# Rework of the routing prologue, the norm statistics and the last expert item of the MoE layer, with added PE warm-up matmuls

A Trainium2 kernel in raw Bass, reviewed for correctness before it was run.

## The reference

~~~python
import jax, jax.numpy as jnp
from jax import lax
import numpy as np
D_MODEL = 1024
BATCH = 1
SEQ = 256
DEPTH = 2
CONV_CH = 512
CONV_K = 3
GLA_HEADS = 4
GLA_DK = 64
GLA_DV = 128
GLA_KW = GLA_HEADS * GLA_DK
GLA_VW = GLA_HEADS * GLA_DV
GLA_RANK = 16
GLA_TAU = 16.0
GLA_CHUNK = 64
N_BRANCH = 2
IN_SIZES = (CONV_CH, CONV_CH, CONV_CH, GLA_KW, GLA_KW, GLA_VW, GLA_VW, GLA_RANK, D_MODEL, D_MODEL)
IN_COLS = 3 * CONV_CH + 2 * GLA_KW + 2 * GLA_VW + GLA_RANK + 2 * D_MODEL
D_FF = 2816
N_EXPERTS = 8
TOP_K = 2
D_FF_EXPERT = 3584
N_DENSE = (DEPTH + 1) // 2
N_MOE = DEPTH // 2
EPS = 1e-6
kernel_name = "hybrid_conv_gla_moe_block"
def rmsnorm(x, g):
    xf = x.astype(jnp.float32)
    y = xf * lax.rsqrt(jnp.mean(xf * xf, axis=-1, keepdims=True) + EPS)
    return (y * g.astype(jnp.float32)).astype(x.dtype)
def short_conv(u, w):
    c = u.shape[-1]
    return lax.conv_general_dilated(u, w.astype(u.dtype)[:, None, :], window_strides=(1,),
                                    padding=[(CONV_K - 1, 0)],
                                    dimension_numbers=("NWC", "WIO", "NWC"),
                                    feature_group_count=c)
def gla(q, k, v, log_a):
    bn, t, h, dk = q.shape
    dv = v.shape[-1]
    L = GLA_CHUNK
    n = t // L
    def to_chunks(z):
        return z.astype(jnp.float32).reshape(bn, n, L, h, z.shape[-1]).transpose(1, 0, 3, 2, 4)
    qc, kc, vc, gc = (to_chunks(z) for z in (q * (dk ** -0.5), k, v, log_a))
    causal = jnp.tril(jnp.ones((L, L), dtype=bool))
    def step(S, inp):
        q_, k_, v_, g_ = inp
        b = jnp.cumsum(g_, axis=-2)
        o_inter = jnp.einsum("bhlk,bhkv->bhlv", q_ * jnp.exp(b), S)
        diff = b[:, :, :, None, :] - b[:, :, None, :, :]
        decay = jnp.exp(jnp.where(causal[:, :, None], diff, -jnp.inf))
        scores = jnp.einsum("bhik,bhjk,bhijk->bhij", q_, k_, decay)
        o = o_inter + jnp.einsum("bhij,bhjv->bhiv", scores, v_)
        b_last = b[:, :, -1:, :]
        S = jnp.exp(b_last[:, :, 0, :])[..., None] * S + jnp.einsum(
            "bhjk,bhjv->bhkv", k_ * jnp.exp(b_last - b), v_)
        return S, o
    S0 = jnp.zeros((bn, h, dk, dv), jnp.float32)
    _, o = lax.scan(step, S0, (qc, kc, vc, gc))
    return o.transpose(1, 0, 3, 2, 4).reshape(bn, t, h, dv)
def token_mixer(hn, w_in, w_a2, b_a, conv_w, gla_norm_g, w_branch, w_out):
    bn, t, _ = hn.shape
    p = hn @ w_in
    idx, acc = [], 0
    for s in IN_SIZES[:-1]:
        acc += s
        idx.append(acc)
    xc, gb_c, gc_c, q, k, v, g_out, a_low, gate_a, gate_b = jnp.split(p, idx, axis=-1)
    y_a = gb_c * short_conv(gc_c * xc, conv_w)
    log_a = jax.nn.log_sigmoid((a_low @ w_a2 + b_a).astype(jnp.float32)) / GLA_TAU
    o = gla(q.reshape(bn, t, GLA_HEADS, GLA_DK), k.reshape(bn, t, GLA_HEADS, GLA_DK),
            v.reshape(bn, t, GLA_HEADS, GLA_DV), log_a.reshape(bn, t, GLA_HEADS, GLA_DK))
    o = rmsnorm(o, gla_norm_g).astype(hn.dtype).reshape(bn, t, GLA_VW)
    y_b = o * jax.nn.silu(g_out)
    ya_d = y_a @ w_branch[0]
    yb_d = y_b @ w_branch[1]
    merged = jax.nn.sigmoid(gate_a) * ya_d + jax.nn.sigmoid(gate_b) * yb_d
    return merged @ w_out
def swiglu(h, w_gate, w_up, w_down):
    return (jax.nn.silu(h @ w_gate) * (h @ w_up)) @ w_down
def moe(h, w_router, w_gate, w_up, w_down):
    logits = (h @ w_router).astype(jnp.float32)
    top_l, top_i = lax.top_k(logits, TOP_K)
    top_w = jax.nn.softmax(top_l, axis=-1)
    gates = jnp.sum(jax.nn.one_hot(top_i, N_EXPERTS, dtype=jnp.float32) * top_w[..., None],
                    axis=-2).astype(h.dtype)
    y = jnp.zeros_like(h)
    for e in range(N_EXPERTS):
        y = y + gates[..., e:e + 1] * swiglu(h, w_gate[e], w_up[e], w_down[e])
    return y
def setup_inputs(seed: int = 0) -> dict:
    key = jax.random.key(seed)
    ks = jax.random.split(key, 24)
    f32 = jnp.float32
    def nrm(k, shape, fan_in):
        return jax.random.normal(k, shape, f32) * (fan_in ** -0.5)
    def gain(k, shape):
        return 1.0 + 0.02 * jax.random.normal(k, shape, f32)
    return {
        "x": jax.random.normal(ks[0], (BATCH, SEQ, D_MODEL), f32),
        "ln1_g": gain(ks[1], (DEPTH, D_MODEL)),
        "w_in": nrm(ks[2], (DEPTH, D_MODEL, IN_COLS), D_MODEL),
        "w_a2": nrm(ks[3], (DEPTH, GLA_RANK, GLA_KW), GLA_RANK),
        "b_a": 0.1 * jax.random.normal(ks[4], (DEPTH, GLA_KW), f32),
        "conv_w": nrm(ks[5], (DEPTH, CONV_K, CONV_CH), CONV_K),
        "gla_norm_g": gain(ks[6], (DEPTH, GLA_DV)),
        "w_branch": nrm(ks[7], (DEPTH, N_BRANCH, CONV_CH, D_MODEL), CONV_CH),
        "w_out": nrm(ks[8], (DEPTH, D_MODEL, D_MODEL), D_MODEL),
        "ln2_g": gain(ks[9], (DEPTH, D_MODEL)),
        "ffn_w_gate": nrm(ks[10], (N_DENSE, D_MODEL, D_FF), D_MODEL),
        "ffn_w_up": nrm(ks[11], (N_DENSE, D_MODEL, D_FF), D_MODEL),
        "ffn_w_down": nrm(ks[12], (N_DENSE, D_FF, D_MODEL), D_FF),
        "w_router": nrm(ks[13], (N_MOE, D_MODEL, N_EXPERTS), D_MODEL),
        "moe_w_gate": nrm(ks[14], (N_MOE, N_EXPERTS, D_MODEL, D_FF_EXPERT), D_MODEL),
        "moe_w_up": nrm(ks[15], (N_MOE, N_EXPERTS, D_MODEL, D_FF_EXPERT), D_MODEL),
        "moe_w_down": nrm(ks[16], (N_MOE, N_EXPERTS, D_FF_EXPERT, D_MODEL), D_FF_EXPERT),
        "final_g": gain(ks[17], (D_MODEL,)),
    }
def reference(x, ln1_g, w_in, w_a2, b_a, conv_w, gla_norm_g, w_branch, w_out, ln2_g,
              ffn_w_gate, ffn_w_up, ffn_w_down, w_router, moe_w_gate, moe_w_up, moe_w_down,
              final_g):
    for l in range(DEPTH):
        x = x + token_mixer(rmsnorm(x, ln1_g[l]), w_in[l], w_a2[l], b_a[l], conv_w[l],
                            gla_norm_g[l], w_branch[l], w_out[l])
        h = rmsnorm(x, ln2_g[l])
        j = l // 2
        if l % 2 == 0:
            x = x + swiglu(h, ffn_w_gate[j], ffn_w_up[j], ffn_w_down[j])
        else:
            x = x + moe(h, w_router[j], moe_w_gate[j], moe_w_up[j], moe_w_down[j])
    return rmsnorm(x, final_g)
_drawn_inputs = setup_inputs
def setup_inputs(seed=0):
    import zlib
    import numpy as np
    out = dict(_drawn_inputs(seed))
    spreads = {}
    factors = {}
    for name, (base, spread) in spreads.items():
        noise = np.random.default_rng([zlib.crc32(name.encode()), seed]).standard_normal(out[name].shape)
        drawn = base * np.exp(spread * noise) if base else spread * noise
        out[name] = __import__('jax').numpy.asarray(drawn.astype(out[name].dtype))
    for name, factor in factors.items():
        out[name] = (out[name] * factor).astype(out[name].dtype)
    return out
~~~

## The kernel before

This version passed the check below.

Parts that the change does not touch are left out, as marked.

~~~python
from contextlib import ExitStack
import numpy as np
import concourse.bass as bass
from concourse import mybir
F32 = mybir.dt.float32
F32R = mybir.dt.float32r
I32 = mybir.dt.int32
ALU = mybir.AluOpType
ACT = mybir.ActivationFunctionType
AX = mybir.AxisListType
P = 128
D = 1024
SEQ = 256
TB = SEQ // P
KT = D // P
DEPTH = 2
CONV = 512
CB = CONV // P
TAPS = 3
HEADS = 4
DK = 64
DV = 128
KW = HEADS * DK
VW = HEADS * DV
HP = HEADS // 2
RANK = 16
TAU = 16.0
L = 64
NCH = SEQ // L
FF = 2816
NE = 8
TOPK = 2
FFE = 3584
EPS = 1e-6
LEVELS = [32, 16, 8, 4, 2, 1]
NL = len(LEVELS)
CHUNK = 2048
PIECE = CHUNK // 2
R = 6
R2 = 2 * R
H = 6
C_X, C_GB, C_GC = 0, CONV, 2 * CONV
C_Q = 3 * CONV
C_K = C_Q + KW
C_V = C_K + KW
C_GO = C_V + VW
C_AL = C_GO + VW
C_GA = C_AL + RANK
C_GBR = C_GA + D
WIN = ([("q", C_Q), ("k", C_K), ("v0", C_V), ("v1", C_V + 256), ("xc0", C_X), ("xc1", C_X + 256),
# ... lines 51 to 53 left out
MIX_CHUNKS = 1 + len(WIN) + 4 + 4
MIX_PIECES = 2 * MIX_CHUNKS
UNIT_NAMES = (["alow"] + [w[0] for w in WIN] + [f"ya{n}" for n in range(4)] + [f"yb{n}" for n in range(4)]
              + [f"wo{n}" for n in range(4)])
UNIT = {name: n for n, name in enumerate(UNIT_NAMES)}
UNIT_PIECES = {"alow": 2, **{w[0]: 4 + 2 * n for n, w in enumerate(WIN)}, "ya0": 44, "ya1": 44, "ya2": 46, "ya3": 46,
               "yb0": 48, "yb1": 48, "yb2": 50, "yb3": 50, "wo0": 56, "wo1": 56, "wo2": 58, "wo3": 58}
N_TURNED = 10
STEPS = FF // 256
FFN_PIECES = 6 * STEPS
ESTEPS = FFE // 512
ITEM_CHUNKS = 6 * ESTEPS
ITEM_PIECES = 2 * ITEM_CHUNKS
SLOTS = 128
EXTRA = (SEQ * TOPK) // (SLOTS + 1)
MAX_ITEMS = NE + EXTRA
MIX_BASE = [0, MIX_PIECES + FFN_PIECES]
FFN_BASE = MIX_PIECES
MOE_BASE = 2 * MIX_PIECES + FFN_PIECES
assert H == 6 and R == 6 and (ITEM_CHUNKS % R, ITEM_PIECES % H, ITEM_CHUNKS // R % 2) == (0, 0, 1)
K_ID, K_PW = 0, 128
K_BASE = K_PW + HEADS
K_TRI, K_ONE, K_IOTA, K_RESET = (K_BASE + P * n for n in range(4))
K_LVL = K_RESET + SEQ
K_REV = K_LVL + (NL + 1) * L
K_EID = K_REV + NE
K_END = K_EID + NE
# ... lines 81 to 96 left out
def trunk(nc, x_d, ln1_d, w_in_d, w_a2_d, small_d, gla_g_d, w_br_d, w_out_d, ln2_d, fg_d, fu_d, fd_d,
          w_r_d, eg_d, eu_d, ed_d, fin_d, const_d, out_d):
    with ExitStack() as ctx:
        def sb(name, shape, dt=F32):
            return ctx.enter_context(nc.sbuf_tensor(name, shape, dt))
        def sem(name):
            return ctx.enter_context(nc.semaphore(name))
        bank = [ctx.enter_context(nc.psum_tensor(f"bank{n}", [P, 512], F32)) for n in range(8)]
        WORK = 16904
# ... lines 106 to 155 left out
        KEPT = WORK - 4096
# ... lines 157 to 225 left out
        NORM_TURNED = [N_TURNED * (n // 2) + 6 * (n % 2) for n in range(4)]
        GATHER = (7, 0, 1, 7)
# ... lines 228 to 233 left out
        def _(sp):
# ... lines 235 to 251 left out
            load(0, rows(w_in_d[0], 0, KT, C_AL, 256))
            sp.dma_start(const[:, K_BASE:K_END], const_d[:, K_BASE:K_END]).then_inc(params_in, 16)
            sp.dma_start(small[:, :, :], small_d.rearrange("l p n -> p l n")).then_inc(params_in, 16)
            sp.dma_start(wa2[:, :, :], w_a2_d.rearrange("l r n -> r l n")).then_inc(params_in, 16)
# ... lines 256 to 291 left out
            def load_slot(n, i, src, r=0):
                count = ITEM_CHUNKS * i + 6 * r + c + n
                sp.wait_ge(lo_done, 2 * (count - R2) + 2)
                sp.wait_ge(raw_in[(c + n) % R], 16 * (ITEM_CHUNKS // R * i + r + (c + n) // R))
                slot = ring_half(n, i, r) * R + (c + n) % R
                sp.dma_start(raw(slot).rearrange("p (k n) -> p k n", k=src.shape[1]), src
                             ).then_inc(raw_in[(c + n) % R], 16)
            def load_item(e, i):
                def gate_up(w, half, col):
                    w = w[0].rearrange("e (k p) n -> e p k n", p=P)[bass.ds(e, 1), :, 4 * half:4 * half + 4, col]
                    return w.rearrange("m p k n -> (m p) k n")
                def down(first):
                    w = ed_d[0].rearrange("e (k p) n -> e p k n", p=P)[bass.ds(e, 1), :, first]
                    return w.rearrange("m p k n -> (m p) k n")
# ... lines 306 to 324 left out
            for n in range(2 * TB):
                t, cols = n // 2, slice(512 * (n % 2), 512 * (n % 2) + 512)
                sp.wait_ge(hn_done, 4 * 4 + n + 1)
                sp.dma_start(out_d[0, t * P:(t + 1) * P, cols], hn[:, t, cols]).then_inc(stored, 16)
            sp.wait_ge(stored, 16 * 2 * TB)
        @block.scalar
        def _(act):
            cur = [0]
            chain = [0]
            def step(ins):
                chain[0] += 1
                ins.then_inc(act_step, 1)
                act.wait_ge(act_step, chain[0])
            def split(q, turn=None, used=None, slot=None):
# ... lines 339 to 346 left out
                nc.scalar.copy(w_hi[:, q % H, :], src).then_inc(hi_done, 1)
            def until(q):
                while cur[0] < q:
                    n = cur[0]
# ... lines 351 to 371 left out
            for l in range(DEPTH):
                base = MIX_BASE[l]
                def after(chunk, base=base):
                    until(base + 2 * chunk + 2 + H)
                if l == 0:
# ... lines 377 to 449 left out
                if l == 0:
# ... lines 451 to 459 left out
                    with act.Fori(0, (STEPS - 1) // 2) as r:
                        for s in range(2):
                            first = q0 + 4 + 6 * s
                            def loop_split(lo, hi, first=first):
                                for n in range(lo, hi):
                                    q = first + H + n
                                    split(q, turn=16 * r + 16 * (q // 2 // R + 1), used=12 * r + q - H + 1)
                            loop_split(0, 2)
                            act.wait_ge(piece_used, 12 * r + first + 2)
                            nc.scalar.activation(sg[:, :], bank[0][:, :], ACT.Silu).then_inc(sg_done, 1)
                            loop_split(2, 4)
# ... lines 471 to 475 left out
                    until(q0 + FFN_PIECES + H - 2)
            nc.scalar.copy(hn_hi[:, :, :], hn[:, :, :]).then_inc(hn_h, 1)
            act.wait_ge(dif_done, 1)
            nc.scalar.activation(rt[:, 64:66], rt[:, 66:68], ACT.Exp).then_inc(pex_done, 1)
            def gather_copies(count):
                for m in range(2):
                    act.wait_ge(gather_full, count + m)
                    nc.scalar.copy(ex_hi[:, 4 * m:4 * m + 4, :],
                                   bank[GATHER[m]][:, :].rearrange("p (k s) -> p k s", k=4)).then_inc(gh_done, 1)
            def output_split(count):
                act.wait_ge(piece_used, count)
                for m in range(2):
                    nc.scalar.copy(ys_hi[:, 512 * m:512 * m + 512], bank[4 + m][:, :]).then_inc(ey_h, 1)
# ... lines 489 to 494 left out
            with act.Fori(0, n_items) as i:
# ... lines 496 to 508 left out
                act.wait_ge(piece_used, ITEM_PIECES * i + q0 + 4)
                nc.scalar.activation(sg[:, :], bank[0][:, :], ACT.Silu).then_inc(esg_done, 1)
                item_split(8, 12)
                act.wait_ge(pt_full, i + 1)
                nc.scalar.copy(perm_t, bank[7][:, 0:SEQ]).then_inc(pt_done, 1)
                with act.Fori(0, ESTEPS - 1) as r:
                    item_split(12, 14, r)
                    act.wait_ge(t_full, ESTEPS * i + r + 1)
                    nc.scalar.copy(eh_hi[:, :, :], bank[6][:, :].rearrange("p (k s) -> p k s", k=4)).then_inc(eh_h, 1)
                    item_split(14, 16, r)
                    act.wait_ge(piece_used, ITEM_PIECES * i + 12 * r + q0 + 12)
                    nc.scalar.activation(sg[:, :], bank[0][:, :], ACT.Silu).then_inc(esg_done, 1)
                    item_split(16, 24, r)
                act.wait_ge(t_full, ESTEPS * i + ESTEPS)
                nc.scalar.copy(eh_hi[:, :, :], bank[6][:, :].rearrange("p (k s) -> p k s", k=4)).then_inc(eh_h, 1)
                gather_copies(4 * i + 5)
            output_split(ITEM_PIECES * n_items + q0)
            norm_squares(4, range(4), 4 * n_items)
        @block.vector
        def _(dve):
            cur = [0]
            chain = [0]
            def step(ins):
                chain[0] += 1
                ins.then_inc(dve_step, 1)
                dve.wait_ge(dve_step, chain[0])
            def split(q, done=None, slot=None):
                dve.wait_ge(hi_done, q + 1 if done is None else done)
                src = raw(slot_of(q // 2) if slot is None else slot, q % 2 * PIECE, PIECE)
                nc.vector.tensor_tensor(w_lo[:, q % H, :], src, w_hi[:, q % H, :].bitcast(F32),
                                        ALU.subtract).then_inc(lo_done, 1)
            def until(q):
                while cur[0] < q:
                    n = cur[0]
                    split(n)
                    cur[0] += 1
            def full(l, name):
                dve.wait_ge(piece_used, MIX_BASE[l] + UNIT_PIECES[name])
                return bank[UNIT[name] % 4]
            def norm(n, add, between=None):
                def mean_square(t):
                    dve.wait_ge(sq_done, 4 * n + 2 * t + 1)
                    nc.vector.tensor_scalar(ms[:, t:t + 1], ss[:, 2 * t:2 * t + 1], 1.0 / D, EPS, ALU.mult, ALU.add
                                            ).then_inc(sq_half, 1)
                    dve.wait_ge(sq_half, 2 * n + t + 1)
                    dve.wait_ge(sq_done, 4 * n + 2 * t + 2)
                    nc.vector.scalar_tensor_tensor(out=ms[:, t:t + 1], in0=ss[:, 2 * t + 1:2 * t + 2], scalar=1.0 / D,
                                                   in1=ms[:, t:t + 1], op0=ALU.mult, op1=ALU.add).then_inc(ms_done, 1)
                def scaled(p):
                    t, cols = p // 2, slice(512 * (p % 2), 512 * (p % 2) + 512)
                    if p % 2 == 0:
                        dve.wait_ge(rs_done, 2 * n + t + 1)
                    if p == 0:
                        dve.wait_ge(gain_in, 16 * (n + 1))
                    nc.vector.scalar_tensor_tensor(out=hn[:, t, cols], in0=x[:, t, cols], scalar=rs[:, t:t + 1],
                                                   in1=gain[:, cols], op0=ALU.mult, op1=ALU.mult
                                                   ).then_inc(hn_done, 1)
                add(0)
                add(1)
                mean_square(0)
                if between is not None:
                    between()
                add(2)
                add(3)
                scaled(0)
                mean_square(1)
                for p in range(1, 4):
                    scaled(p)
            def norm_transposed(n, parts):
                for m in parts:
                    dve.wait_ge(th_done, 4 * n + m + 1)
                    nc.vector.tensor_tensor(xt_lo[:, 2 * m:2 * m + 2, :],
                                            bank[4 * (n % 2) + m][:, :].rearrange("p (k t) -> p k t", k=2),
                                            xt_hi[:, 2 * m:2 * m + 2, :].bitcast(F32), ALU.subtract
                                            ).then_inc(tl_done, 1)
            def residual_add(p, src, n):
                t, cols = p // 2, slice(512 * (p % 2), 512 * (p % 2) + 512)
                nc.vector.tensor_tensor(x[:, t, cols], x[:, t, cols], src[:, :], ALU.add).then_inc(x_new, 1)
            nc.vector.memset(zeros[:, :].bitcast(F32), 0.0).then_inc(init_done, 1)
            for l in range(DEPTH):
                base = MIX_BASE[l]
                taps = small[:, l, 0:CB * TAPS].rearrange("p (b j) -> p b j", b=CB)
                bias = small[:, l, CB * TAPS:CB * TAPS + HP]
                def after(chunk, base=base):
                    until(base + 2 * chunk + 2 + H)
                if l == 0:
# ... lines 595 to 713 left out
                for n in range(2):
                    dve.wait_ge(yt_h, 2 * l + n + 1)
                    nc.vector.tensor_tensor(yb_lo[:, 2 * n:2 * n + 2, :],
                                            bank[4 + n][:, :].rearrange("p (b t) -> p b t", b=2),
                                            yb_hi[:, 2 * n:2 * n + 2, :].bitcast(F32), ALU.subtract).then_inc(yt_l, 1)
                after(22)
                branch_a(1)
                for n in range(2):
# ... lines 722 to 728 left out
                    for m in range(2):
# ... lines 730 to 733 left out
                        nc.vector.tensor_tensor(gate[:, 1, kk:kk + 2, :], gate[:, 1, kk:kk + 2, :],
                                                gate[:, 0, kk:kk + 2, :], ALU.add).then_inc(mg_made, 1)
                    until(base + 2 * (23 + n) + 2 + H)
                    for m in range(2):
                        kk = 4 * n + 2 * m
                        dve.wait_ge(mg_h, 4 * l + 2 * n + m + 1)
                        nc.vector.tensor_tensor(xt_lo[:, kk:kk + 2, :], gate[:, 1, kk:kk + 2, :],
                                                xt_hi[:, kk:kk + 2, :].bitcast(F32), ALU.subtract).then_inc(mg_l, 1)
                until(base + MIX_PIECES + H - 4)
                def add_mixer(p, l=l):
# ... lines 744 to 746 left out
                    else:
                        dve.wait_ge(piece_used, MIX_BASE[l] + MIX_PIECES - 2 + 2 * half)
                    residual_add(p, bank[UNIT[f"wo{2 * half + t}"] % 4], 2 * l + 1)
                norm(2 * l + 1, add_mixer, lambda: until(MIX_BASE[l] + MIX_PIECES + H - 3))
                norm_transposed(2 * l + 1, (0, 1))
                until(base + MIX_PIECES + H - 2)
                norm_transposed(2 * l + 1, (2, 3))
                until(base + MIX_PIECES + H)
                if l == 0:
                    def hidden(count, s, used):
                        dve.wait_ge(sg_done, count)
                        dve.wait_ge(piece_used, used)
                        nc.vector.tensor_tensor(hf[:, s, :], sg[:, :], bank[1][:, :], ALU.mult).then_inc(hf_done, 1)
                        dve.wait_ge(fh_h, count)
                        nc.vector.tensor_tensor(fh_lo[:, s, :, :], hf[:, s, :].rearrange("p (k t) -> p k t", k=2),
                                                fh_hi[:, s, :, :].bitcast(F32), ALU.subtract).then_inc(fh_l, 1)
                    dve.wait_ge(wr_h, 1)
                    nc.vector.tensor_tensor(wr_lo[:, :, :], wr_raw[:, :, :], wr_hi[:, :, :].bitcast(F32), ALU.subtract
# ... lines 765 to 772 left out
                                split(q + n, done=12 * r + q + n + 1)
                            hidden(2 * r + s + 2, 1 - s, 12 * r + q0 + 8 + 6 * s)
                            for n in range(4, 6):
                                split(q + n, done=12 * r + q + n + 1)
                    cur[0] = q0 + 4 + 6 * (STEPS - 1) + H
                    until(q0 + FFN_PIECES + H - 2)
            nc.vector.memset(keys[:, :, :], 0.0)
            nc.vector.memset(gates[:, :, :], 0.0)
            step(nc.vector.memset(perm_t.bitcast(F32), 0.0))
            def r2(at):
                return rt[:, at:at + TB]
            def r8(at):
                return rt[:, at:at + TB * NE].rearrange("p (b e) -> p b e", b=TB)
            lg, one1, one2, tmp = r8(0), r8(16), r8(32), r8(48)
            m1, m2, k1, pex, dif, p1, p2 = r2(68), r2(70), r2(72), r2(64), r2(66), r2(74), r2(76)
# ... lines 788 to 805 left out
                step(ins)
            pick(lg, m1, one1)
            step(nc.vector.scalar_tensor_tensor(out=lg, in0=one1, scalar=-3.0e38, in1=lg, op0=ALU.mult, op1=ALU.add))
            pick(lg, m2, one2)
            nc.vector.tensor_tensor(dif, m2, m1, ALU.subtract).then_inc(dif_done, 1)
            nc.vector.tensor_tensor(mask, one1, one2, ALU.add).then_inc(mask_done, 1)
            dve.wait_ge(hn_h, 1)
            nc.vector.tensor_tensor(hn_lo[:, :, :], hn[:, :, :], hn_hi[:, :, :].bitcast(F32), ALU.subtract
                                    ).then_inc(hn_l, 1)
            dve.wait_ge(rank_full, 1)
            step(nc.vector.tensor_copy(cnt, bank[5][:, TB * NE:TB * NE + NE]))
            nc.vector.scalar_tensor_tensor(out=keys[:, :, 0:NE],
                                           in0=bank[5][:, 0:TB * NE].rearrange("p (b e) -> p b e", b=TB),
                                           scalar=1.0, in1=mask, op0=ALU.add, op1=ALU.mult).then_inc(rank_read, 1)
            dve.wait_ge(rank_read, 1)
            def make_perm(i):
                for t in range(TB):
                    ins = nc.vector.tensor_scalar(perm[:, t, :], const[:, K_IOTA:K_IOTA + SLOTS],
                                                  keys[:, t, i], None, ALU.is_equal)
                ins.then_inc(perm_done, 1)
            make_perm(slice(0, 1))
            dve.wait_ge(pex_done, 1)
            step(nc.vector.tensor_scalar(p1, pex, 1.0, None, ALU.add))
            step(nc.vector.reciprocal(p1, p1))
            step(nc.vector.tensor_tensor(p2, pex, p1, ALU.mult))
            for t in range(TB):
                ins = nc.vector.tensor_scalar(gates[:, t, 1:1 + NE], one1[:, t, :], p1[:, t:t + 1], None, ALU.mult)
            step(ins)
            for t in range(TB):
                ins = nc.vector.scalar_tensor_tensor(out=gates[:, t, 1:1 + NE], in0=one2[:, t, :], scalar=p2[:, t:t + 1],
                                                     in1=gates[:, t, 1:1 + NE], op0=ALU.mult, op1=ALU.add)
            step(ins)
            step(nc.vector.tensor_scalar(over, cnt, float(SLOTS), None, ALU.is_gt))
            step(nc.vector.tensor_tensor_scan(run, const[:, K_ONE:K_ONE + NE], over, 0.0, ALU.mult, ALU.add))
            nc.vector.tensor_copy(fitems[:, 1:1 + NE], const[:, K_EID:K_EID + NE])
            nc.vector.tensor_scalar(fitems[:, 0:1], run[:, NE - 1:NE], float(NE), None, ALU.add)
            for n in range(EXTRA):
                ins = nc.vector.scalar_tensor_tensor(out=sel[:, n, :], in0=run, scalar=float(n + 1), in1=over,
                                                     op0=ALU.is_equal, op1=ALU.mult)
            step(ins)
            picked = [(keys[:, t, 0:NE], keys[:, t, NE:NE + EXTRA]) for t in range(TB)]
            picked += [(gates[:, t, 1:1 + NE], gates[:, t, 1 + NE:1 + NE + EXTRA]) for t in range(TB)]
            picked += [(const[:, K_EID:K_EID + NE], fitems[:, 1 + NE:1 + NE + EXTRA])]
            for n, (src, _) in enumerate(picked):
                ins = nc.vector.tensor_tensor(prod[:, n, :, :], sel, src.unsqueeze(1).to_broadcast([P, EXTRA, NE]), ALU.mult)
            step(ins)
            for n, (_, dst) in enumerate(picked):
                ins = nc.vector.tensor_reduce(dst, prod[:, n, :, :], AX.X, ALU.add)
            step(ins)
            step(nc.vector.tensor_scalar(keys[:, :, NE:NE + EXTRA], keys[:, :, NE:NE + EXTRA], -float(SLOTS), None, ALU.add))
            nc.vector.tensor_copy(items[:, :], fitems).then_inc(routed, 1)
            def gather_copies(count):
                for m in range(2):
                    dve.wait_ge(gather_full, count + m)
                    nc.vector.tensor_copy(ex_lo[:, 4 * m:4 * m + 4, :],
                                          bank[GATHER[2 + m]][:, :].rearrange("p (k s) -> p k s", k=4)).then_inc(gl_done, 1)
            def output_split(count):
                for m in range(2):
                    dve.wait_ge(ey_h, count + m + 1)
                    nc.vector.tensor_tensor(ys_lo[:, 512 * m:512 * m + 512], bank[4 + m][:, :],
                                            ys_hi[:, 512 * m:512 * m + 512].bitcast(F32), ALU.subtract).then_inc(ey_l, 1)
            def residual(n, count, i):
                t, half = n // 2, n % 2
                cols = slice(512 * half, 512 * half + 512)
                dve.wait_ge(scat_full, count + n + 1)
                nc.vector.scalar_tensor_tensor(out=x[:, t, cols], in0=bank[6 + n % 2][:, :], scalar=gates[:, t, i],
                                               in1=x[:, t, cols], op0=ALU.mult, op1=ALU.add).then_inc(scat_done, 1)
            gather_copies(3)
            dve.wait_ge(routed, 1)
            n_items = dve.value_load(items[0:1, 0:1], min_val=NE, max_val=MAX_ITEMS)
            q0 = MOE_BASE
            with dve.Fori(0, n_items) as i:
                def item_split(lo, hi, r=None):
                    for n in range(lo, hi):
                        done = ITEM_PIECES * i + q0 + n + 1
# ... lines 881 to 893 left out
                item_split(10, 12)
                def hidden(count, used):
                    dve.wait_ge(esg_done, count)
                    dve.wait_ge(piece_used, used)
                    nc.vector.tensor_tensor(hf[:, 0, :], sg[:, :], bank[1][:, :], ALU.mult).then_inc(ehf_done, 1)
                def hidden_lo(count):
                    dve.wait_ge(eh_h, count)
                    nc.vector.tensor_tensor(eh_lo[:, :, :], bank[6][:, :].rearrange("p (k s) -> p k s", k=4),
                                            eh_hi[:, :, :].bitcast(F32), ALU.subtract).then_inc(eh_l, 1)
                hidden(ESTEPS * i + 1, ITEM_PIECES * i + q0 + 8)
                dve.wait_ge(pt_full, i + 1)
                make_perm(bass.ds(i + 1, 1))
                with dve.Fori(0, ESTEPS - 1) as r:
                    item_split(12, 14, r)
                    hidden_lo(ESTEPS * i + r + 1)
                    item_split(14, 20, r)
                    hidden(ESTEPS * i + r + 2, ITEM_PIECES * i + 12 * r + q0 + 16)
                    item_split(20, 24, r)
                hidden_lo(ESTEPS * i + ESTEPS)
                gather_copies(4 * i + 7)
            output_split(2 * n_items)
            norm(4, lambda p: residual(p, 4 * n_items, bass.ds(n_items, 1)))
        @block.gpsimd
        def _(pool):
            chain = [0]
            def step(ins):
                chain[0] += 1
                ins.then_inc(pool_step, 1)
                pool.wait_ge(pool_step, chain[0])
            def root(n):
                for t in range(TB):
                    pool.wait_ge(ms_done, 2 * n + t + 1)
                    nc.gpsimd.tensor_tensor(rs[:, t:t + 1], ms[:, t:t + 1], const[:, K_PW:K_PW + 1], ALU.pow
                                            ).then_inc(rs_done, 1)
            pool.wait_ge(base_in, 16)
            for l in range(DEPTH):
                root(2 * l)
                for h in range(HP):
                    pool.wait_ge(b_done, l + 1)
                    b_h = bb[:, h, :]
                    for n, m in enumerate(LEVELS):
# ... lines 935 to 940 left out
                    nc.gpsimd.tensor_tensor(ex[:, NL, :].rearrange("p (c m) -> p c m", m=L),
                                            blk[:, :, L - 1:L].to_broadcast([P, NCH, L]), blk, ALU.subtract
                                            ).then_inc(expo_done, 1)
                    pool.wait_ge(exp_done, HP * l + h + 1)
                    if h == 0:
                        pool.wait_ge(q_done, l + 1)
                        pool.wait_ge(k_done, l + 1)
                        if l:
                            pool.wait_ge(o_full, TB * l)
                    nc.gpsimd.tensor_tensor(kdT[:, h, :], kT[:, h, :], ex[:, NL, :], ALU.mult).then_inc(kd_made, 1)
                    if h == 0:
                        pool.wait_ge(eb_done, l + 1)
                        nc.gpsimd.tensor_tensor(qiT[:, :, :], qT[:, :, :], eb[:, :, :], ALU.mult).then_inc(qi_done, 1)
                    if h:
                        pool.wait_ge(sc_full, 4 * l + 2)
                    for n in range(NL):
                        nc.gpsimd.tensor_tensor(qe[:, n, :], qT[:, h, :], ex[:, n, :], ALU.mult)
                        ins = nc.gpsimd.tensor_tensor(ke[:, n, :], kT[:, h, :], ex[:, n, :], ALU.mult)
                    ins.then_inc(qk_done, 1)
                    pool.wait_ge(qk_done, HP * l + h + 1)
                pool.wait_ge(silu_done, 2 * l + 2)
                if l == 0:
                    pool.wait_ge(params_in, 80)
                for t in range(TB):
                    g4 = gs[:, t, :].rearrange("p (h n) -> p h n", h=HEADS)
                    ins = nc.gpsimd.tensor_tensor(g4, g4, glag[:, l, :].unsqueeze(1).to_broadcast([P, HEADS, DV]), ALU.mult)
                ins.then_inc(gs_done, 1)
                for t in range(TB):
                    pool.wait_ge(oms_done, TB * l + t + 1)
                    nc.gpsimd.tensor_tensor(ors[:, t, :], oss[:, t, :], const[:, K_PW:K_PW + HEADS], ALU.pow
                                            ).then_inc(ors_done, 1)
                root(2 * l + 1)
            root(2 * DEPTH)
        @block.tensor
        def _(pe):
            def mm(out, lhs, rhs, first=False, last=False):
                return nc.tensor.matmul(out, lhs, rhs, start=first, stop=last, skip_group_check=True)
            def mm3(out, sta, mov, first=False, last=False):
                mm(out, sta[0], mov[0], first)
                mm(out, sta[0], mov[1])
# ... lines 981 to 1022 left out
                        kk = 4 * half + k
                        for t in range(TB):
                            ins = mm3(out[:, t * 256:(t + 1) * 256],
                                      (xt_hi[:, kk, t * P:(t + 1) * P], xt_lo[:, kk, t * P:(t + 1) * P]),
                                      pair(w, lambda a: a[:, k, :]), kk == 0 and t == 0, kk == KT - 1 and t == TB - 1)
                    ins.then_inc(piece_used, 1)
            pe.wait_ge(base_in, 16)
            for l in range(DEPTH):
                base = MIX_BASE[l]
                norm_transposed(2 * l)
                out = claim(l, "alow")
                channels(out, base, 1, ready=8 * l)
                def win(n, base=base, l=l):
                    name = WIN[n][0]
                    out = claim(l, name)
# ... lines 1038 to 1114 left out
                for a in range(2):
# ... lines 1116 to 1126 left out
                    if a == 0:
                        ins.then_inc(o_part, 1)
                def branch(q0, y, first, names, l=l):
                    outs = [claim(l, name) for name in names]
                    for half in range(2):
                        w = pair(piece(q0 + half), lambda a: a.rearrange("p (k n) -> p k n", k=2))
                        for k in range(2):
                            kk = 2 * half + k
                            if first is not None and k == 0:
                                pe.wait_ge(yt_l, first + half + 1)
                            for b in range(4):
                                ins = mm3(outs[b // 2][:, b % 2 * SEQ:(b % 2 + 1) * SEQ],
# ... lines 1139 to 1186 left out
                if l == 0:
                    q0 = FFN_BASE
                    def up(q, counts, free, ready=None):
# ... lines 1190 to 1194 left out
                        channels(bank[1], q + 2, counts=counts[2:4])
                    def down_part(w, s, k, t, half, last=False):
                        return mm3(bank[4 + 2 * t + half][:, :],
                                   (fh_hi[:, s, k, t * P:(t + 1) * P], fh_lo[:, s, k, t * P:(t + 1) * P]),
                                   pair(w, lambda a: a[:, 512 * half:512 * half + 512]), False, last)
                    def down(q, s, counts, count):
                        pe.wait_ge(fh_l, count)
                        for k in range(2):
                            w = piece(q + k, done=counts[k])
# ... lines 1204 to 1207 left out
                    up(q0, (None,) * 4, None, ready=4)
                    pe.wait_ge(init_done, 1)
                    pe.wait_ge(tl_done, 8)
                    for n in range(4):
# ... lines 1212 to 1233 left out
                          k == 0, k == KT - 1)
            ins.then_inc(lg_full, 1)
            pe.wait_ge(lt_done, 1)
            for t in range(TB):
                ins = nc.tensor.transpose(bank[1][:, t * NE:(t + 1) * NE], lt[:, t * P:(t + 1) * P], ident[0:NE, 0:NE])
            ins.then_inc(lg_full, 1)
            pe.wait_ge(mask_done, 1)
            masks = rt[:, 80:96].rearrange("p (b e) -> p b e", b=TB)
            tri = const[:, K_TRI:K_TRI + P]
            nc.tensor.matmul(bank[5][:, 0:NE], tri, masks[:, 0, :], start=True, stop=True)
            nc.tensor.matmul(bank[5][:, NE:2 * NE], tri, masks[:, 1, :], start=True, stop=False)
            nc.tensor.matmul(bank[5][:, NE:2 * NE], ones, masks[:, 0, :], start=False, stop=True)
            nc.tensor.matmul(bank[5][:, 2 * NE:3 * NE], ones, masks[:, 0, :], start=True, stop=False)
            nc.tensor.matmul(bank[5][:, 2 * NE:3 * NE], ones, masks[:, 1, :], start=False, stop=True
                             ).then_inc(rank_full, 1)
            def gather(m, src):
                for d in range(4):
                    dd = 4 * (m % 2) + d
                    for t in range(TB):
                        ins = mm(bank[GATHER[m]][:, d * SLOTS:(d + 1) * SLOTS], src[:, t, dd * P:(dd + 1) * P],
                                 perm[:, t, :], d == 0 and t == 0, d == 3 and t == TB - 1)
                ins.then_inc(gather_full, 1)
            def clear_output():
                for m in range(2):
                    ins = mm(bank[4 + m][:, :], zeros[:, :], zeros[:, 0:1].to_broadcast([P, 512]), True)
                return ins
            def scatter(first, i, lo_count):
                for n in (first, first + 1):
                    t, half = n // 2, n % 2
                    if n < 2:
                        pe.wait_ge(ey_l, lo_count + n + 1)
                    if n == 0:
                        pe.wait_ge(gl_done, 2 * i + 2)
                    if n >= 2:
                        pe.wait_ge(scat_done, 4 * i + n - 1)
                    cols = slice(512 * half, 512 * half + 512)
                    lhs = perm_t[:, t * P:(t + 1) * P]
                    mm(bank[6 + n % 2][:, :], lhs, ys_hi[:, cols], True)
                    mm(bank[6 + n % 2][:, :], lhs, ys_lo[:, cols], False, True).then_inc(scat_full, 1)
            pe.wait_ge(rank_full, 1)
            pe.wait_ge(rank_read, 1)
            clear_output().then_inc(cleared, 1)
            pe.wait_ge(perm_done, 1)
            pe.wait_ge(hn_l, 1)
            gather(0, hn_hi)
            gather(1, hn_hi)
            gather(2, hn_lo)
            pe.wait_ge(gh_done, 1)
            gather(3, hn_lo)
            pe.wait_ge(routed, 1)
            n_items = pe.value_load(items[0:1, 0:1], min_val=NE, max_val=MAX_ITEMS)
            q0 = MOE_BASE
            with pe.Fori(0, n_items) as i:
                def done(n, r=None):
                    d = ITEM_PIECES * i + q0 + n + 1
                    return d if r is None else d + 12 * r
                def expert_up(out, n0, halves, r=None):
                    for s in halves:
# ... lines 1292 to 1296 left out
                        ins.then_inc(piece_used, 1)
                def transposes(count, free=None):
                    pe.wait_ge(ehf_done, count)
                    for k in range(4):
                        ins = nc.tensor.transpose(bank[6][:, k * P:(k + 1) * P], hf[:, 0, k * P:(k + 1) * P], ident)
                    ins.then_inc(t_full, 1)
                def expert_down(n0, count, halves, r=None):
                    for s in halves:
                        if s == 0:
                            pe.wait_ge(eh_l, count)
                        w = piece(q0 + n0 + s, done=done(n0 + s, r))
                        for half in range(2):
# ... lines 1309 to 1311 left out
                pe.wait_ge(gl_done, 2 * i + 2)
                pe.wait_ge(gh_done, 2 * i + 2)
                expert_up(bank[0], 0, range(4))
                scatter(0, i, 2 * i)
# ... lines 1316 to 1323 left out
                with pe.Fori(0, ESTEPS - 1) as r:
                    pe.wait_ge(esg_done, ESTEPS * i + r + 1)
                    expert_up(bank[0], 8, range(2), r)
                    transposes(ESTEPS * i + r + 1)
                    expert_up(bank[0], 8, range(2, 4), r)
                    expert_up(bank[1], 12, range(4), r)
                    expert_down(16, ESTEPS * i + r + 1, range(4), r)
                transposes(ESTEPS * i + ESTEPS)
                pe.wait_ge(perm_done, i + 2)
                pe.wait_ge(pt_done, i + 1)
                gather(0, hn_hi)
                pe.wait_ge(esg_done, ESTEPS * i + ESTEPS)
                gather(1, hn_hi)
                gather(2, hn_lo)
                expert_down(80, ESTEPS * i + ESTEPS, range(2))
                pe.wait_ge(gh_done, 2 * i + 3)
                gather(3, hn_lo)
                expert_down(80, ESTEPS * i + ESTEPS, range(2, 4))
            scatter(0, n_items, 2 * n_items)
            scatter(2, n_items, 2 * n_items)
def kernel(**inputs):
    import concourse.bacc as _bacc
    from concourse.bass_utils import run_bass_kernel_spmd as _run
    nc = _bacc.Bacc("TRN2", target_bir_lowering=False, num_devices=1, dynamic_dma_scratch_size=1024)
    a = {name: np.ascontiguousarray(value) for name, value in inputs.items()}
# ... lines 1349 to 1356 left out
    args = [nc.dram_tensor(name, value.shape, F32, kind="ExternalInput").ap() for name, value in arrays.items()]
    args.append(nc.dram_tensor("out_0_dram", (1, SEQ, D), F32, kind="ExternalOutput").ap())
# ... lines 1359 to 1362 left out
~~~

## The change

The change shortens the serial stretch between the last mixer and the first expert. The low half of the normed activations moves from VectorE to GpSimd in two halves. Gate weights, buffer clears and the last two weight splits leave the path that leads to the first expert. The gather for an item that does not exist is skipped on the last trip with a conditional on PE, ScalarE and VectorE, and the norm starts its second mean square earlier. Zero matmuls into bank 7 keep the PE clock up at the start and while the router picks its experts.

~~~diff
--- before.py
+++ after.py
@@ -520,9 +520,10 @@
                     nc.scalar.activation(sg[:, :], bank[0][:, :], ACT.Silu).then_inc(esg_done, 1)
                     item_split(16, 24, r)
                 act.wait_ge(t_full, ESTEPS * i + ESTEPS)
                 nc.scalar.copy(eh_hi[:, :, :], bank[6][:, :].rearrange("p (k s) -> p k s", k=4)).then_inc(eh_h, 1)
-                gather_copies(4 * i + 5)
+                with act.If(n_items > i + 1):
+                    gather_copies(4 * i + 5)
             output_split(ITEM_PIECES * n_items + q0)
             norm_squares(4, range(4), 4 * n_items)
         @block.vector
         def _(dve):
@@ -545,12 +546,13 @@
             def full(l, name):
                 dve.wait_ge(piece_used, MIX_BASE[l] + UNIT_PIECES[name])
                 return bank[UNIT[name] % 4]
             def norm(n, add, between=None):
-                def mean_square(t):
+                def first_square(t):
                     dve.wait_ge(sq_done, 4 * n + 2 * t + 1)
                     nc.vector.tensor_scalar(ms[:, t:t + 1], ss[:, 2 * t:2 * t + 1], 1.0 / D, EPS, ALU.mult, ALU.add
                                             ).then_inc(sq_half, 1)
+                def mean_square(t):
                     dve.wait_ge(sq_half, 2 * n + t + 1)
                     dve.wait_ge(sq_done, 4 * n + 2 * t + 2)
                     nc.vector.scalar_tensor_tensor(out=ms[:, t:t + 1], in0=ss[:, 2 * t + 1:2 * t + 2], scalar=1.0 / D,
                                                    in1=ms[:, t:t + 1], op0=ALU.mult, op1=ALU.add).then_inc(ms_done, 1)
@@ -564,13 +566,15 @@
                                                    in1=gain[:, cols], op0=ALU.mult, op1=ALU.mult
                                                    ).then_inc(hn_done, 1)
                 add(0)
                 add(1)
+                first_square(0)
                 mean_square(0)
                 if between is not None:
                     between()
                 add(2)
                 add(3)
+                first_square(1)
                 scaled(0)
                 mean_square(1)
                 for p in range(1, 4):
                     scaled(p)
@@ -584,8 +588,11 @@
             def residual_add(p, src, n):
                 t, cols = p // 2, slice(512 * (p % 2), 512 * (p % 2) + 512)
                 nc.vector.tensor_tensor(x[:, t, cols], x[:, t, cols], src[:, :], ALU.add).then_inc(x_new, 1)
             nc.vector.memset(zeros[:, :].bitcast(F32), 0.0).then_inc(init_done, 1)
+            nc.vector.memset(keys[:, :, :], 0.0)
+            nc.vector.memset(gates[:, :, :], 0.0)
+            step(nc.vector.memset(perm_t.bitcast(F32), 0.0))
             for l in range(DEPTH):
                 base = MIX_BASE[l]
                 taps = small[:, l, 0:CB * TAPS].rearrange("p (b j) -> p b j", b=CB)
                 bias = small[:, l, CB * TAPS:CB * TAPS + HP]
@@ -750,10 +757,10 @@
                 norm(2 * l + 1, add_mixer, lambda: until(MIX_BASE[l] + MIX_PIECES + H - 3))
                 norm_transposed(2 * l + 1, (0, 1))
                 until(base + MIX_PIECES + H - 2)
                 norm_transposed(2 * l + 1, (2, 3))
-                until(base + MIX_PIECES + H)
                 if l == 0:
+                    until(base + MIX_PIECES + H)
                     def hidden(count, s, used):
                         dve.wait_ge(sg_done, count)
                         dve.wait_ge(piece_used, used)
                         nc.vector.tensor_tensor(hf[:, s, :], sg[:, :], bank[1][:, :], ALU.mult).then_inc(hf_done, 1)
@@ -775,11 +782,8 @@
                             for n in range(4, 6):
                                 split(q + n, done=12 * r + q + n + 1)
                     cur[0] = q0 + 4 + 6 * (STEPS - 1) + H
                     until(q0 + FFN_PIECES + H - 2)
-            nc.vector.memset(keys[:, :, :], 0.0)
-            nc.vector.memset(gates[:, :, :], 0.0)
-            step(nc.vector.memset(perm_t.bitcast(F32), 0.0))
             def r2(at):
                 return rt[:, at:at + TB]
             def r8(at):
                 return rt[:, at:at + TB * NE].rearrange("p (b e) -> p b e", b=TB)
@@ -808,11 +812,8 @@
             step(nc.vector.scalar_tensor_tensor(out=lg, in0=one1, scalar=-3.0e38, in1=lg, op0=ALU.mult, op1=ALU.add))
             pick(lg, m2, one2)
             nc.vector.tensor_tensor(dif, m2, m1, ALU.subtract).then_inc(dif_done, 1)
             nc.vector.tensor_tensor(mask, one1, one2, ALU.add).then_inc(mask_done, 1)
-            dve.wait_ge(hn_h, 1)
-            nc.vector.tensor_tensor(hn_lo[:, :, :], hn[:, :, :], hn_hi[:, :, :].bitcast(F32), ALU.subtract
-                                    ).then_inc(hn_l, 1)
             dve.wait_ge(rank_full, 1)
             step(nc.vector.tensor_copy(cnt, bank[5][:, TB * NE:TB * NE + NE]))
             nc.vector.scalar_tensor_tensor(out=keys[:, :, 0:NE],
                                            in0=bank[5][:, 0:TB * NE].rearrange("p (b e) -> p b e", b=TB),
@@ -823,36 +824,26 @@
                     ins = nc.vector.tensor_scalar(perm[:, t, :], const[:, K_IOTA:K_IOTA + SLOTS],
                                                   keys[:, t, i], None, ALU.is_equal)
                 ins.then_inc(perm_done, 1)
             make_perm(slice(0, 1))
-            dve.wait_ge(pex_done, 1)
-            step(nc.vector.tensor_scalar(p1, pex, 1.0, None, ALU.add))
-            step(nc.vector.reciprocal(p1, p1))
-            step(nc.vector.tensor_tensor(p2, pex, p1, ALU.mult))
-            for t in range(TB):
-                ins = nc.vector.tensor_scalar(gates[:, t, 1:1 + NE], one1[:, t, :], p1[:, t:t + 1], None, ALU.mult)
-            step(ins)
-            for t in range(TB):
-                ins = nc.vector.scalar_tensor_tensor(out=gates[:, t, 1:1 + NE], in0=one2[:, t, :], scalar=p2[:, t:t + 1],
-                                                     in1=gates[:, t, 1:1 + NE], op0=ALU.mult, op1=ALU.add)
-            step(ins)
             step(nc.vector.tensor_scalar(over, cnt, float(SLOTS), None, ALU.is_gt))
             step(nc.vector.tensor_tensor_scan(run, const[:, K_ONE:K_ONE + NE], over, 0.0, ALU.mult, ALU.add))
             nc.vector.tensor_copy(fitems[:, 1:1 + NE], const[:, K_EID:K_EID + NE])
             nc.vector.tensor_scalar(fitems[:, 0:1], run[:, NE - 1:NE], float(NE), None, ALU.add)
             for n in range(EXTRA):
                 ins = nc.vector.scalar_tensor_tensor(out=sel[:, n, :], in0=run, scalar=float(n + 1), in1=over,
                                                      op0=ALU.is_equal, op1=ALU.mult)
             step(ins)
-            picked = [(keys[:, t, 0:NE], keys[:, t, NE:NE + EXTRA]) for t in range(TB)]
-            picked += [(gates[:, t, 1:1 + NE], gates[:, t, 1 + NE:1 + NE + EXTRA]) for t in range(TB)]
-            picked += [(const[:, K_EID:K_EID + NE], fitems[:, 1 + NE:1 + NE + EXTRA])]
-            for n, (src, _) in enumerate(picked):
-                ins = nc.vector.tensor_tensor(prod[:, n, :, :], sel, src.unsqueeze(1).to_broadcast([P, EXTRA, NE]), ALU.mult)
-            step(ins)
-            for n, (_, dst) in enumerate(picked):
-                ins = nc.vector.tensor_reduce(dst, prod[:, n, :, :], AX.X, ALU.add)
-            step(ins)
+            def picked(pairs):
+                for n, (src, _) in enumerate(pairs):
+                    ins = nc.vector.tensor_tensor(prod[:, n, :, :], sel, src.unsqueeze(1).to_broadcast([P, EXTRA, NE]),
+                                                  ALU.mult)
+                step(ins)
+                for n, (_, dst) in enumerate(pairs):
+                    ins = nc.vector.tensor_reduce(dst, prod[:, n, :, :], AX.X, ALU.add)
+                step(ins)
+            picked([(keys[:, t, 0:NE], keys[:, t, NE:NE + EXTRA]) for t in range(TB)]
+                   + [(const[:, K_EID:K_EID + NE], fitems[:, 1 + NE:1 + NE + EXTRA])])
             step(nc.vector.tensor_scalar(keys[:, :, NE:NE + EXTRA], keys[:, :, NE:NE + EXTRA], -float(SLOTS), None, ALU.add))
             nc.vector.tensor_copy(items[:, :], fitems).then_inc(routed, 1)
             def gather_copies(count):
                 for m in range(2):
@@ -870,8 +861,21 @@
                 dve.wait_ge(scat_full, count + n + 1)
                 nc.vector.scalar_tensor_tensor(out=x[:, t, cols], in0=bank[6 + n % 2][:, :], scalar=gates[:, t, i],
                                                in1=x[:, t, cols], op0=ALU.mult, op1=ALU.add).then_inc(scat_done, 1)
             gather_copies(3)
+            until(MOE_BASE + H)
+            dve.wait_ge(pex_done, 1)
+            step(nc.vector.tensor_scalar(p1, pex, 1.0, None, ALU.add))
+            step(nc.vector.reciprocal(p1, p1))
+            step(nc.vector.tensor_tensor(p2, pex, p1, ALU.mult))
+            for t in range(TB):
+                ins = nc.vector.tensor_scalar(gates[:, t, 1:1 + NE], one1[:, t, :], p1[:, t:t + 1], None, ALU.mult)
+            step(ins)
+            for t in range(TB):
+                ins = nc.vector.scalar_tensor_tensor(out=gates[:, t, 1:1 + NE], in0=one2[:, t, :], scalar=p2[:, t:t + 1],
+                                                     in1=gates[:, t, 1:1 + NE], op0=ALU.mult, op1=ALU.add)
+            step(ins)
+            picked([(gates[:, t, 1:1 + NE], gates[:, t, 1 + NE:1 + NE + EXTRA]) for t in range(TB)])
             dve.wait_ge(routed, 1)
             n_items = dve.value_load(items[0:1, 0:1], min_val=NE, max_val=MAX_ITEMS)
             q0 = MOE_BASE
             with dve.Fori(0, n_items) as i:
@@ -909,9 +913,10 @@
                     item_split(14, 20, r)
                     hidden(ESTEPS * i + r + 2, ITEM_PIECES * i + 12 * r + q0 + 16)
                     item_split(20, 24, r)
                 hidden_lo(ESTEPS * i + ESTEPS)
-                gather_copies(4 * i + 7)
+                with dve.If(n_items > i + 1):
+                    gather_copies(4 * i + 7)
             output_split(2 * n_items)
             norm(4, lambda p: residual(p, 4 * n_items, bass.ds(n_items, 1)))
         @block.gpsimd
         def _(pool):
@@ -969,8 +974,13 @@
                     pool.wait_ge(oms_done, TB * l + t + 1)
                     nc.gpsimd.tensor_tensor(ors[:, t, :], oss[:, t, :], const[:, K_PW:K_PW + HEADS], ALU.pow
                                             ).then_inc(ors_done, 1)
                 root(2 * l + 1)
+            pool.wait_ge(hn_h, 1)
+            for half in range(2):
+                cols = slice(512 * half, 512 * half + 512)
+                nc.gpsimd.tensor_tensor(hn_lo[:, :, cols], hn[:, :, cols], hn_hi[:, :, cols].bitcast(F32), ALU.subtract
+                                        ).then_inc(hn_l, 1)
             root(2 * DEPTH)
         @block.tensor
         def _(pe):
             def mm(out, lhs, rhs, first=False, last=False):
@@ -1025,8 +1035,13 @@
                             ins = mm3(out[:, t * 256:(t + 1) * 256],
                                       (xt_hi[:, kk, t * P:(t + 1) * P], xt_lo[:, kk, t * P:(t + 1) * P]),
                                       pair(w, lambda a: a[:, k, :]), kk == 0 and t == 0, kk == KT - 1 and t == TB - 1)
                     ins.then_inc(piece_used, 1)
+            def keep_warm(count):
+                for _ in range(count):
+                    mm(bank[7][:, :], zeros[:, :], zeros[:, 0:1].to_broadcast([P, 512]), True, True)
+            pe.wait_ge(init_done, 1)
+            keep_warm(16)
             pe.wait_ge(base_in, 16)
             for l in range(DEPTH):
                 base = MIX_BASE[l]
                 norm_transposed(2 * l)
@@ -1236,8 +1251,9 @@
             pe.wait_ge(lt_done, 1)
             for t in range(TB):
                 ins = nc.tensor.transpose(bank[1][:, t * NE:(t + 1) * NE], lt[:, t * P:(t + 1) * P], ident[0:NE, 0:NE])
             ins.then_inc(lg_full, 1)
+            keep_warm(12)
             pe.wait_ge(mask_done, 1)
             masks = rt[:, 80:96].rearrange("p (b e) -> p b e", b=TB)
             tri = const[:, K_TRI:K_TRI + P]
             nc.tensor.matmul(bank[5][:, 0:NE], tri, masks[:, 0, :], start=True, stop=True)
@@ -1256,15 +1272,17 @@
             def clear_output():
                 for m in range(2):
                     ins = mm(bank[4 + m][:, :], zeros[:, :], zeros[:, 0:1].to_broadcast([P, 512]), True)
                 return ins
-            def scatter(first, i, lo_count):
+            def scatter(first, i, lo_count, gathered=True):
                 for n in (first, first + 1):
                     t, half = n // 2, n % 2
                     if n < 2:
                         pe.wait_ge(ey_l, lo_count + n + 1)
-                    if n == 0:
+                    if n == 0 and gathered:
                         pe.wait_ge(gl_done, 2 * i + 2)
+                    elif n == 0:
+                        pe.wait_ge(pt_done, i)
                     if n >= 2:
                         pe.wait_ge(scat_done, 4 * i + n - 1)
                     cols = slice(512 * half, 512 * half + 512)
                     lhs = perm_t[:, t * P:(t + 1) * P]
@@ -1273,12 +1291,13 @@
             pe.wait_ge(rank_full, 1)
             pe.wait_ge(rank_read, 1)
             clear_output().then_inc(cleared, 1)
             pe.wait_ge(perm_done, 1)
-            pe.wait_ge(hn_l, 1)
             gather(0, hn_hi)
             gather(1, hn_hi)
+            pe.wait_ge(hn_l, 1)
             gather(2, hn_lo)
+            pe.wait_ge(hn_l, 2)
             pe.wait_ge(gh_done, 1)
             gather(3, hn_lo)
             pe.wait_ge(routed, 1)
             n_items = pe.value_load(items[0:1, 0:1], min_val=NE, max_val=MAX_ITEMS)
@@ -1328,19 +1347,21 @@
                     expert_up(bank[0], 8, range(2, 4), r)
                     expert_up(bank[1], 12, range(4), r)
                     expert_down(16, ESTEPS * i + r + 1, range(4), r)
                 transposes(ESTEPS * i + ESTEPS)
-                pe.wait_ge(perm_done, i + 2)
-                pe.wait_ge(pt_done, i + 1)
-                gather(0, hn_hi)
-                pe.wait_ge(esg_done, ESTEPS * i + ESTEPS)
-                gather(1, hn_hi)
-                gather(2, hn_lo)
+                with pe.If(n_items > i + 1):
+                    pe.wait_ge(perm_done, i + 2)
+                    pe.wait_ge(pt_done, i + 1)
+                    gather(0, hn_hi)
+                    pe.wait_ge(esg_done, ESTEPS * i + ESTEPS)
+                    gather(1, hn_hi)
+                    gather(2, hn_lo)
                 expert_down(80, ESTEPS * i + ESTEPS, range(2))
-                pe.wait_ge(gh_done, 2 * i + 3)
-                gather(3, hn_lo)
+                with pe.If(n_items > i + 1):
+                    pe.wait_ge(gh_done, 2 * i + 3)
+                    gather(3, hn_lo)
                 expert_down(80, ESTEPS * i + ESTEPS, range(2, 4))
-            scatter(0, n_items, 2 * n_items)
+            scatter(0, n_items, 2 * n_items, False)
             scatter(2, n_items, 2 * n_items)
 def kernel(**inputs):
     import concourse.bacc as _bacc
     from concourse.bass_utils import run_bass_kernel_spmd as _run
~~~

## The check

The check is the build for the chip, then a run in the instruction-level simulator with its race detector on. The run must end, and the outputs must be finite and agree with the reference within bounds. The ways it can end:

A. it passes
B. a data race: two accesses to the same memory (SBUF, PSUM or DRAM) that nothing orders, a PSUM bank conflict among them
C. a semaphore race: a wait that different increments can meet, or an increment or clear that is not ordered with a wait and can change what the wait sees
D. deadlock or hang: instructions wait on each other for ever, whether the build finds the cycle, the simulator stops, or the run times out
E. NaN or inf turns up in an output or on the way
F. wrong values: finite, but they differ from the reference by more than the check allows
G. a read of memory that was never written or still holds another tile's data, or an access out of bounds
H. the build refuses the kernel: no space, an operand or instruction that the hardware rules do not allow, or a check of the builder such as low-precision accumulation
I. the chip stops the program with an error

## The review, before the run

**Least trusted: `hn_hi` before the first gather.**
- ScalarE writes it in `nc.scalar.copy(hn_hi[:, :, :], hn[:, :, :]).then_inc(hn_h, 1)`. PE reads it in `gather(0, hn_hi)` and `gather(1, hn_hi)`.
- The old order was indirect. VectorE did `dve.wait_ge(hn_h, 1)`, made `hn_lo` and raised `hn_l`, and PE did `pe.wait_ge(hn_l, 1)` before gather 0.
- The change takes the `hn_h` wait off VectorE and gives it to GpSimd. It also moves PE's `hn_l` wait below gathers 0 and 1.
- PE's visible waits before gather 0 are `lt_done`, `mask_done`, `rank_full`, `rank_read` and `perm_done`. `rank_full` is PE's own. The mask, rank-read and perm signals come from VectorE.
- `lt_done` cannot come from ScalarE after the copy. The next thing ScalarE does is `act.wait_ge(dif_done, 1)`, and `dif` needs the logits.

Does VectorE still learn of the copy by another route?
- `pex_done` is raised after the copy, but its wait moved below `gather_copies(3)`.
- `sq_done`, `th_done` and the `hi_done` counts (up to 186 by then) come from ScalarE instructions ahead of the copy.
- GpSimd waits on `hn_h`, but its `hn_l` reaches PE only after gather 1.

No visible edge joins the write to those reads. In time the copy probably ends first, because the router chain is long, so values may well be right. A race detector that follows semaphores should still report it. Only a wait in the omitted lines could close this, and the old code had no need of one.

**`hn_lo` on GpSimd.** Half 0 covers columns 0–511, which gather 2 reads behind `hn_l >= 1`. Half 1 serves gather 3 behind `hn_l >= 2`. Both increments come from one engine in order. The write is now earlier than the logits, so an alias of `hn_lo` with `lt` or the transposed operands would be exposed; the layout is not shown. In norm 4, VectorE's `scaled` overwrites `hn` only after `rs_done` from GpSimd's later `root(4)`.

**Last-trip conditional.** All three engines test `n_items > i + 1`.
- At the start of trip i, `gl_done` and `gh_done` stand at 2 + 2i, which meets the waits for `2 * i + 2`.
- `gather_full` reaches 4i+5 to 4i+8 only on trips that gather.
- The final scatter writes banks 6 and 7. Bank 6 is freed by `eh_l`. Bank 7 and `perm_t` are covered by `pe.wait_ge(pt_done, i)` with i = `n_items`.
- Bank 0 has no later writer, so skipping the `esg_done` wait is harmless.

**Deferred splits.** MOE_BASE is 182. VectorE stops at 186 and `until(MOE_BASE + H)` finishes 186 and 187 before the loop. What it waits on first (rank and gathers) does not need those pieces, and `routed` is already raised for the loader. No cycle appears.

**Norm.** `sq_half` still counts 2n+1, 2n+2. `first_square(1)` needs square 2, which follows `add(2)` and not `scaled(0)`. This is safe.

**Early memsets.** `zeros` is ordered to PE by `init_done`. `keys` and `gates` are overwritten where they matter, and column 0 of `gates` multiplies zeros on trip 0. Aliasing with the work area is not visible, but finite leftovers would do no harm.

**Gates after routing.** `one1`, `one2`, `pex` and `sel` must survive until then. The visible `rt` offsets do not overlap. `prod` is reused behind `step`.

**`keep_warm`.** Bank 7's earlier readers finish by `tl_done` 16, which the logits need for `xt_lo`. The later users of the bank are PE writes, and start flags make stale written-bits harmless.

**Build.** A per-engine `If` on two register values and an F32R output from GpSimd are small risks.

Chances: A 13%, B 73%, C 2%, D 3%, E 1%, F 2%, G 1%, H 5%, I 0%.

Forecast: B.

## The result

The version failed with a data race.

~~~text
RaceCondition: Single-core race (core 0)
READ(area) without proper synchronization with prior op WRITE(area) which is Activation instruction #318, but this READ is only synchronized with Activation instructions through #315.
Prior Instruction I-1510 : ACT TensorCopy out=[dt.float32r@area_set:[[5632, 128], [1, 2048]]] in=[dt.float32@mem_set+25096:[[29192, 128], [1, 2048]]]  update:S[hn_h]++1
Current Instruction I-7257 :  PE Matmult wait:S[perm_done]>=1 out=[dt.float32@bank7_set:[[512, 128], [1, 128]]] in=[dt.float32r@area_set+5120:[[5632, 128], [1, 128]], dt.float32r@area_set:[[5632, 128], [1, 128]]] start_tensor_calc=True stop_tensor_calc=False tile_size=(128, 128) tile_position=(0, 0) 
~~~

## The repair

A later version passed the same check. Against the failing version:

~~~diff
--- before.py
+++ after.py
@@ -1286,18 +1286,19 @@
                         pe.wait_ge(scat_done, 4 * i + n - 1)
                     cols = slice(512 * half, 512 * half + 512)
                     lhs = perm_t[:, t * P:(t + 1) * P]
                     mm(bank[6 + n % 2][:, :], lhs, ys_hi[:, cols], True)
                     mm(bank[6 + n % 2][:, :], lhs, ys_lo[:, cols], False, True).then_inc(scat_full, 1)
             pe.wait_ge(rank_full, 1)
             pe.wait_ge(rank_read, 1)
             clear_output().then_inc(cleared, 1)
             pe.wait_ge(perm_done, 1)
+            pe.wait_ge(hn_h, 1)
             gather(0, hn_hi)
             gather(1, hn_hi)
             pe.wait_ge(hn_l, 1)
             gather(2, hn_lo)
             pe.wait_ge(hn_l, 2)
             pe.wait_ge(gh_done, 1)
             gather(3, hn_lo)
             pe.wait_ge(routed, 1)
             n_items = pe.value_load(items[0:1, 0:1], min_val=NE, max_val=MAX_ITEMS)
~~~

## Why

**What is unordered.** ScalarE writes the high half of the normed activations once, after the layer loop: `nc.scalar.copy(hn_hi[:, :, :], hn[:, :, :]).then_inc(hn_h, 1)`. PE reads it as an operand of `gather(0, hn_hi)` and `gather(1, hn_hi)` before the item loop. In the failing version no semaphore path joins the two.

**How the edge was lost.** Before the change, the order reached PE through VectorE, by two routes.
- VectorE waited on `hn_h`, made `hn_lo` and raised `hn_l`. PE waited on `hn_l` before `gather(0, hn_hi)`.
- That same `hn_h` wait stood ahead of the first `make_perm(slice(0, 1))` in VectorE's program. So `perm_done`, and `rank_read` before it, also implied that the copy had ended.

The change moves the `hn_lo` subtraction and its `hn_h` wait to GpSimd, which cuts the second route. It also moves PE's `pe.wait_ge(hn_l, 1)` below gathers 0 and 1, which cuts the first. Before the item loop, `hn_l` now protects only the readers of `hn_lo`.

**How the message arises.** The prior access is the ACT copy that carries `update:S[hn_h]++1`. It writes 2048 elements per partition at the start of `area`; 2048 is two token blocks of 1024, so this is all of `hn_hi`. The current access is a PE matmul that waits for `perm_done` to reach 1, writes `bank7_set` and has `start_tensor_calc=True`.

`GATHER[0]` is 7, so this is the first matmul of `gather(0, hn_hi)`, with d = 0 and t = 0. Its operand at `area_set` is `hn_hi[:, 0, 0:128]`; the one at `area_set+5120` fits `perm[:, 0, :]`. PE's order with ScalarE reaches instruction #315, and the copy is #318. The checker therefore reports a race.

**The repair.** It adds one line, `pe.wait_ge(hn_h, 1)`, ahead of `gather(0, hn_hi)`.
- The increment sits on the copy itself, so the wait gives PE a direct order on the write.
- The printed code raises `hn_h` once, so 1 is the full count.
- GpSimd's wait on the same semaphore does not consume it.
- ScalarE issues the copy before `act.wait_ge(dif_done, 1)`, so the new wait adds no visible cycle.

This cures the fault: it supplies the missing dependency and does not hide the access. Gather 1 follows the wait in PE's order and is covered too. The version with this line passed the check.

**What has nothing to do with it.** The repair leaves all the rest of the change in place, among it the `If` blocks, `keep_warm`, the split of `mean_square`, the early memsets, the late gate weights, the deferred splits, the split of `hn_lo` into two halves and the `scatter` argument. The moved `pex_done` wait is not the cause either. It already stood below the first `make_perm` and so did not feed the first increment of `perm_done`, the one that gather 0 waits for.

**What is not settled.** The identity of ACT instructions #316 and #317 depends on lines left out. So does the instruction through which PE is synchronized to #315. Restoring the old place of `pe.wait_ge(hn_l, 1)` should also order the reads, since GpSimd raises `hn_l` after its `hn_h` wait; that is not run.

## On a chip

The hazard is real on a chip: the Trainium skill's page "Trainium Architecture — The Big Picture" says that engines run independently and that unsynchronised access to the same memory is a hazard, so gathers 0 and 1 could read old bytes of `area` and give the first item wrong activations. The router work between the copy and `perm_done` probably lets the copy finish first, so a given run may well come out right. Nothing shown measures that timing.

## The review in hindsight

The review named the cause and the letter. The deciding step was to list PE's waits before gather 0 and ask of each whether its producer had itself waited for the copy; that led to "No visible edge joins the write to those reads." The tool named that very pair, in gather 0.

One detail is loose. The review says of `pex_done` that "its wait moved below `gather_copies(3)`", as if the move had closed off a route. In the old code that wait already came after `make_perm(slice(0, 1))`, so it could not have reached PE through the first `perm_done` even there. The second lost route was VectorE's `hn_h` wait, which stood ahead of the first `make_perm`. The review notes its removal but does not spell out that `perm_done` had been carrying it. The forecast does not depend on this.

## What to carry to other kernels

When a computation moves to another engine, its waits move with it, and the semaphores that the old engine raises later may stop implying them. For each buffer, list the readers that relied on such an implied order, and check that each still has a path from the writer. When a wait is moved down past some readers, check every buffer it covered, not only the one it is named for: here `hn_l` had been guarding `hn_hi` as well as `hn_lo`.
